# A change to a kernel

A Trainium2 kernel in raw Bass. Each change is traced through the code before it is run; then its result is given, and at the end why.

## The inputs

From the reference program:

~~~python
D_MODEL = 1024
BATCH = 1
SEQ = 1024
DEPTH = 2
DEC_BATCH = 1
DEC_SEQ = 512
PAST_LEN = 128
GRID_W = 64
Q_BLOCK = 128
EPS = 1e-6
ROPE_THETA = 10000.0
NEG_INF = -1e30
A_HEADS = 8
A_HEAD_DIM = 64
DILATED_CONFIGS = ((128, 1), (512, 4), (2048, 16))
MLA_HEADS = 8
MLA_Q_RANK = 256
MLA_KV_RANK = 128
MLA_NOPE_DIM = 64
MLA_ROPE_DIM = 32
MLA_V_DIM = 64
C_HEADS = 16
C_KV_HEADS = 4
C_HEAD_DIM = 64
A_WIDTH = A_HEADS * A_HEAD_DIM
B_WIDTH = MLA_HEADS * MLA_V_DIM
AB_WIDTH = A_WIDTH + B_WIDTH
SPLIT_AB = list(np.cumsum([A_WIDTH, A_WIDTH, A_WIDTH, MLA_Q_RANK, MLA_KV_RANK, MLA_ROPE_DIM]))
IN_AB = 3 * A_WIDTH + MLA_Q_RANK + MLA_KV_RANK + MLA_ROPE_DIM + AB_WIDTH
C_WIDTH = C_HEADS * C_HEAD_DIM
C_KV_WIDTH = C_KV_HEADS * C_HEAD_DIM
SPLIT_C = list(np.cumsum([C_WIDTH, C_KV_WIDTH, C_KV_WIDTH]))
IN_C = C_WIDTH + 2 * C_KV_WIDTH + C_WIDTH
N_EVEN_LAYERS = (DEPTH + 1) // 2
N_ODD_LAYERS = DEPTH // 2
kernel_name = "hybrid_dilated_mla_axial_gqa_encoder"
def setup_inputs(seed: int = 0) -> dict:
    key = jax.random.key(seed)
    ks = jax.random.split(key, 16)
    def w(k, shape, fan_in):
        return jax.random.normal(k, shape, jnp.float32) * (fan_in ** -0.5)
    def gain(k, shape):
        return 1.0 + 0.05 * jax.random.normal(k, shape, jnp.float32)
    return {
        "x_prompt": jax.random.normal(ks[0], (BATCH, SEQ, D_MODEL), jnp.float32),
        "x_sample": jax.random.normal(ks[1], (DEC_BATCH, DEC_SEQ, D_MODEL), jnp.float32),
        "norm_pre": gain(ks[2], (DEPTH, D_MODEL)),
        "norm_post": gain(ks[3], (DEPTH, D_MODEL)),
        "w_in_ab": w(ks[4], (N_EVEN_LAYERS, D_MODEL, IN_AB), D_MODEL),
        "mla_q_norm": gain(ks[5], (N_EVEN_LAYERS, MLA_Q_RANK)),
        "w_uq": w(ks[6], (N_EVEN_LAYERS, MLA_Q_RANK, MLA_HEADS * (MLA_NOPE_DIM + MLA_ROPE_DIM)), MLA_Q_RANK),
        "mla_kv_norm": gain(ks[7], (N_EVEN_LAYERS, MLA_KV_RANK)),
        "w_ukv": w(ks[8], (N_EVEN_LAYERS, MLA_KV_RANK, MLA_HEADS * (MLA_NOPE_DIM + MLA_V_DIM)), MLA_KV_RANK),
        "w_out_ab": w(ks[9], (N_EVEN_LAYERS, AB_WIDTH, D_MODEL), AB_WIDTH),
        "w_in_c": w(ks[10], (N_ODD_LAYERS, D_MODEL, IN_C), D_MODEL),
        "c_q_norm": gain(ks[11], (N_ODD_LAYERS, C_HEAD_DIM)),
        "c_k_norm": gain(ks[12], (N_ODD_LAYERS, C_HEAD_DIM)),
        "w_out_c": w(ks[13], (N_ODD_LAYERS, C_WIDTH, D_MODEL), C_WIDTH),
    }
def setup_inputs(seed=0):
    import zlib
    import numpy as np
    out = dict(_drawn_inputs(seed))
    spreads = {}
    factors = {'mla_q_norm': 3.33}
    for name, (base, spread) in spreads.items():
        noise = np.random.default_rng([zlib.crc32(name.encode()), seed]).standard_normal(out[name].shape)
        drawn = base * np.exp(spread * noise) if base else spread * noise
        out[name] = __import__('jax').numpy.asarray(drawn.astype(out[name].dtype))
    for name, factor in factors.items():
        out[name] = (out[name] * factor).astype(out[name].dtype)
    return out
~~~

## The kernel

This version passes the check below. Parts that the changes do not touch are left out, as marked.

~~~python
# ... lines 1 to 3 stand in the diff
F32 = mybir.dt.float32
F32R = mybir.dt.float32r
ALU = mybir.AluOpType
ACT = mybir.ActivationFunctionType
AX_X = mybir.AxisListType.X
P = 128
D = 1024
KT = D // P
SEQ, DEC = 1024, 512
T = SEQ + DEC
CH = 512
NC = T // CH
TT = T // P
EPS = 1e-6
HD = 64
ROPE = 32
BOWN, BCROSS, BLOW = 896, 192, 384
BW = BOWN + 2 * BCROSS
# ... lines 22 to 25 left out
def wait_count(eng, sem, value):
    if isinstance(value, int) and value <= 0:
        return
    eng.wait_ge(sem, value)
# ... lines 30 to 39 left out
class Arena:
    def __init__(self, nc):
        self.nc, self.sems = nc, []
    def sem(self, name):
        self.sems.append(self.nc.alloc_semaphore(name=name))
        return self.sems[-1]
# ... lines 46 to 49 left out
    def scope(self):
        return Scope(self.nc)
class Scope(ExitStack):
# ... lines 53 to 55 left out
    def sb(self, name, shape, dtype=F32):
        return self.enter_context(self.nc.sbuf_tensor(name, shape, dtype))
    def both(self, name, shape):
# ... lines 59 to 64 stand in the diff
    tiles = [("latent", t) for t in range(3)] + [("rope key", 0)] + [("qA", t) for t in range(4)] + [
        ("kA", t) for t in range(4)]
    gates = [("gate", t) for t in range(KT)]
    W = [("x", t, 8, D) for t in range(12)] + [("values", u % 4, 2, D) for u in range(8)] + [
        ("uq", 0, 2, D), ("uq rope", 0, 2, 512), ("ukv", 0, 1, D)] + [("x", 12 + t, 8, D) for t in range(8)]
    V0, L0, G0 = 12, 20, 23
    U = [(tiles[t], t, c) for c in range(NC) for t in range(2)]
# ... lines 72 to 82 left out
    for n, (_, w, _) in enumerate(U):
# ... lines 84 to 95 left out
    LAG = 4
# ... lines 97 to 102 left out
    place = {n: i for i, n in enumerate(order)}
    late = [n for n in order if kind[n] in ("qA", "kA") or n in ropes]
# ... lines 105 to 112 left out
    x_in = [[ar.sem(f"e_x_in{c}_{k}") for k in range(0, KT, 2)] for c in range(NC)]
    x_hi, x_sq, x_sum, x_lo_v, x_lo_p = (ar.sem(f"e_x_{n}") for n in ("hi", "sq", "sum", "lo_v", "lo_p"))
    total, deviation, rstd_ready = ar.sem("e_total"), ar.sem("e_deviation"), ar.sem("e_rstd")
    tok_ready, tok_done = ar.sem("e_tok_ready"), ar.sem("e_tok_done")
    raw_in = [ar.sem(f"e_raw_in{i}") for i in range(2)]
    w_mul, w_hi, w_lo, v_used = (ar.sem(f"e_w_{n}") for n in ("mul", "hi", "lo", "v_used"))
    mm_done, acc_read = ar.sem("e_mm_done"), ar.sem("e_acc_read")
    l_sq, l_add, l_norm, l_hi, l_lo = (ar.sem(f"e_l_{n}") for n in ("sq", "add", "norm", "hi", "lo"))
# ... lines 121 to 127 left out
        XH = sc.sb("e_XH", [P, KT, T], F32R)
        XF, XL = sc.both("e_XL", [P, KT, T])
        LF, LL = sc.both("e_LL", [P, 3, T])
        LH = sc.sb("e_LH", [P, 3, T], F32R)
        rstd = sc.sb("e_rstd", [P, T])
# ... lines 133 to 141 left out
        sq = [sc.sb(f"e_sq{i}", [P, CH]) for i in range(2)]
# ... lines 143 to 145 left out
        acc = sc.banks("e_acc", 6)
        ssb = sc.banks("e_ssb", 2)
        sums = [ssb[:, i * CH:(i + 1) * CH] for i in range(2)]
        block = sc.enter_context(nc.Block())
        def cols(c):
            return slice(c * CH, (c + 1) * CH)
# ... lines 152 to 184 left out
            def load_x(c):
                for k in range(0, KT, 2):
                    sp.dma_start(XF[:, k:k + 2, cols(c)],
                                 A["xT"].rearrange("(k p) t -> p k t", p=P)[:, k:k + 2, cols(c)]
                                 ).then_inc(x_in[c][k // 2], 16)
# ... lines 190 to 249 left out
            def low_weights(w):
                pool.wait_ge(w_hi, w + 1)
                pool.wait_ge(w_mul, w + 1)
                width = W[w][3]
                nc.gpsimd.tensor_tensor(wl[w % 2][:, 0:width], raw[w % 2][:, 0:width],
                                        wh[w % 2][:, 0:width].bitcast(F32), ALU.subtract).then_inc(w_lo, 1)
# ... lines 256 to 298 left out
            def square_sum(i, x):
                wait_count(pe, deviation, i - 1)
                nc.tensor.matmul(sums[i % 2], ones[:], x, start=True, stop=True).then_inc(total, 1)
# ... lines 302 to 384 left out
            def high_weights(w):
                act.wait_ge(w_mul, w + 1)
                if w >= 2 and W[w - 2][0] == "values" and W[w - 2][1] < 3:
                    act.wait_ge(v_used, (w - 2 - V0) // 4 * 3 + W[w - 2][1] + 1)
                elif w >= 2:
                    act.wait_ge(mm_done, last_unit[w - 2] + 1)
                nc.scalar.activation(wh[w % 2][:, 0:W[w][3]], raw[w % 2][:, 0:W[w][3]], ACT.Copy).then_inc(w_hi, 1)
# ... lines 392 to 487 left out
            def reciprocal(i, x):
                dve.wait_ge(deviation, i + 1)
                nc.vector.reciprocal(x, x).then_inc(rstd_ready, 1)
# ... lines 491 to 534 left out
            def low(n):
                i, r = place[n], rows(n)
                out = sl[stage_of(i)][r, :]
                dve.wait_ge(hi_done, i + 1)
                if n in ropes:
                    dve.wait_ge(r_sum, ropes.index(n) + 1)
                    full = ta[ropes.index(n) % 3][r, :]
                else:
                    dve.wait_ge(acc_read, n + 1)
                    full = out
                nc.vector.tensor_tensor(out.bitcast(F32R), full, sh[stage_of(i)][r, :], ALU.subtract
                                        ).then_inc(lo_done, 1)
# ... lines 547 to 588 left out
def inner(nc, ar, S, A, ones, epst, gain):
    V0 = 12
    tiles = [("gate", t) for t in range(2)] + [("qC", t) for t in range(8)] + [("kC", t) for t in range(2)]
    late_gates = [("gate", t) for t in range(2, KT)]
    W = [("x", 10 + t, 8, D) for t in range(2)] + [("x", t, 8, D) for t in range(10)] + [
        ("values", u, 2, 512) for u in range(4)] + [("x", 12 + t, 8, D) for t in range(6)]
    U = [(tiles[t], t, c) for c in range(NC) for t in range(2)]
# ... lines 596 to 605 left out
    for n, (_, w, _) in enumerate(U):
# ... lines 607 to 617 left out
    x_in = [[ar.sem(f"n_x_in{c}_{k}") for k in range(0, KT, 2)] for c in range(NC)]
    x_hi, x_sq, x_sum, x_lo_v, x_lo_p = (ar.sem(f"n_x_{n}") for n in ("hi", "sq", "sum", "lo_v", "lo_p"))
    total, deviation, rstd_ready = ar.sem("n_total"), ar.sem("n_deviation"), ar.sem("n_rstd")
    tok_ready, tok_done = ar.sem("n_tok_ready"), ar.sem("n_tok_done")
    raw_in = [ar.sem(f"n_raw_in{i}") for i in range(2)]
    w_mul, w_hi, w_lo, v_used = (ar.sem(f"n_w_{n}") for n in ("mul", "hi", "lo", "v_used"))
    mm_done, acc_read = ar.sem("n_mm_done"), ar.sem("n_acc_read")
    q_sq, q_sum, q_log, q_rstd = (ar.sem(f"n_q_{n}") for n in ("sq", "sum", "log", "rstd"))
# ... lines 626 to 631 left out
    with ar.scope() as sc:
        XH = sc.sb("n_XH", [P, KT, T], F32R)
        XF, XL = sc.both("n_XL", [P, KT, T])
        rstd = sc.sb("n_rstd", [P, T])
# ... lines 636 to 646 left out
        sq = [sc.sb(f"n_sq{i}", [P, CH]) for i in range(2)]
# ... lines 648 to 650 left out
        acc = sc.banks("n_acc", 6)
        ssb = sc.banks("n_ssb", 2)
        sums = [ssb[:, i * CH:(i + 1) * CH] for i in range(2)]
        block = sc.enter_context(nc.Block())
        def cols(c):
            return slice(c * CH, (c + 1) * CH)
# ... lines 657 to 671 left out
            def load_x(c):
                for k in range(0, KT, 2):
                    sp.dma_start(XF[:, k:k + 2, cols(c)],
                                 S["X1"].rearrange("(k p) t -> p k t", p=P)[:, k:k + 2, cols(c)]
                                 ).then_inc(x_in[c][k // 2], 16)
# ... lines 677 to 729 left out
            def low_weights(w):
                pool.wait_ge(w_hi, w + 1)
                pool.wait_ge(w_mul, w + 1)
                width = W[w][3]
                nc.gpsimd.tensor_tensor(wl[w % 2][:, 0:width], raw[w % 2][:, 0:width],
                                        wh[w % 2][:, 0:width].bitcast(F32), ALU.subtract).then_inc(w_lo, 1)
# ... lines 736 to 770 left out
            def square_sum(i, x):
                wait_count(pe, deviation, i - 1)
                nc.tensor.matmul(sums[i % 2], ones[:], x, start=True, stop=True).then_inc(total, 1)
# ... lines 774 to 845 left out
            def high_weights(w):
                act.wait_ge(w_mul, w + 1)
                if w >= 2 and W[w - 2][0] == "values" and W[w - 2][1] < 3:
                    act.wait_ge(v_used, W[w - 2][1] + 1)
                elif w >= 2:
                    act.wait_ge(mm_done, last_unit[w - 2] + 1)
                nc.scalar.activation(wh[w % 2][:, 0:W[w][3]], raw[w % 2][:, 0:W[w][3]], ACT.Copy).then_inc(w_hi, 1)
# ... lines 853 to 925 left out
        def _(dve):
# ... lines 927 to 981 left out
            def low(n):
                i = qk.index(n)
                dve.wait_ge(r_norm, i + 1)
                dve.wait_ge(hi_done, i + 1)
                nc.vector.tensor_tensor(sl[stage_of(n)][:].bitcast(F32R), ta[i % 3][:], sh[stage_of(n)][:], ALU.subtract
                                        ).then_inc(lo_done, 1)
# ... lines 988 to 990 left out
            for n in range(N):
# ... lines 992 to 998 left out
                if n - 2 in qk and n < v0:
                    low(n - 2)
                if n in (4, 8):
                    prepare(n // 2 - 2)
# ... lines 1003 to 1009 stand in the diff
    LAG = 3
    SLOW_HI, SLOW_LO = (3, 5), (4, 8)
    NA = sum(x[0] == "a" for x in heads)
    stacked = [x[0] != "b" for x in heads]
# ... lines 1014 to 1018 left out
    unit0 = [sum(n_units[:h]) for h in range(NH + 1)]
# ... lines 1020 to 1022 left out
        at, n = [], [0, 0]
# ... lines 1024 to 1039 left out
    def side_of(t, side, sample):
        n = 256 if sample else CH
# ... lines 1042 to 1047 stand in the diff
    in_k3 = [ar.sem(f"{tag}_in_k3{i}") for i in range(2)]
    in_v = [ar.sem(f"{tag}_in_v{i}") for i in range(2)]
    const_in, const_set = ar.sem(f"{tag}_const_in"), ar.sem(f"{tag}_const_set")
    s_ready, e_done, pv_done = (ar.sem(f"{tag}_{n}") for n in ("s_ready", "e_done", "pv_done"))
    p_hi = (ar.sem(f"{tag}_p_hi_act"), ar.sem(f"{tag}_p_hi_dve"))
    p_lo = (ar.sem(f"{tag}_p_lo_pool"), ar.sem(f"{tag}_p_lo_dve"))
    m_ready, m_done, m_both = (ar.sem(f"{tag}_{n}") for n in ("m_ready", "m_done", "m_both"))
    mt_ready, aug_done = ar.sem(f"{tag}_mt"), ar.sem(f"{tag}_aug")
    o_prompt, o_sample = ar.sem(f"{tag}_o_prompt"), ar.sem(f"{tag}_o_sample")
# ... lines 1057 to 1074 stand in the diff
        MS = sc.sb(f"{tag}_MS", [P, NQ, 2])
# ... lines 1076 to 1089 stand in the diff
            o = BOWN + (1 - side) * BCROSS + 32 - P * m
            return t[:, o + v0:o + v1]
        SA = sc.banks(f"{tag}_SA", 2)
        SM = sc.banks(f"{tag}_SM", 2)
# ... lines 1094 to 1099 stand in the diff
        def keys(h):
            k = key_of[h]
            return KA[k % 3], KB[k % 2], VH[k % 2], VL[k % 2]
        def used(t, h, s):
            if h >= NA:
                return t[:]
            if s < 2:
# ... lines 1107 to 1112 stand in the diff
                    [(BD[:], A["bias_dist"]), (BL_[:], A["bias_count"]), (slope[:], A["slopes"])] if NA else []):
                sp.dma_start(dst, src).then_inc(const_in, 16)
            def rows(name, part, i, n):
                return S[name, part][i * n:(i + 1) * n, :]
            def load_max(h):
                kind, i = heads[h][0:2]
                q, k = Q1[h % 3], key_of[h]
                sp.dma_start(q[0:HD, :].bitcast(F32), rows("q" + kind.upper(), "hi", i, HD)).then_inc(in_q[h % 3], 16)
# ... lines 1121 to 1150 left out
            def load_values(h):
                kind, i = heads[h][0:2]
                b = key_of[h] % 2
# ... lines 1154 to 1159 stand in the diff
            load_max(1)
            for h in range(NH + 1):
                if 1 <= h:
                    sp.wait_ge(s_ready, NS * h)
# ... lines 1164 to 1167 left out
                if h == 0 and h + 1 < NH:
                    load_rest(1)
                    if new_key[1]:
# ... lines 1171 to 1176 stand in the diff
                        load_values(h + 1)
                    sp.wait_ge(o_prompt, h)
                    row = heads[h - 1][2]
                    b = (h - 1) % 2
                    sp.dma_start(S["O"][row * HD:(row + 1) * HD, 0:SEQ], OB[b][:, 0:SEQ]).then_inc(st_prompt[b], 16)
                if h < NH:
# ... lines 1183 to 1191 stand in the diff
            return (u - NQ) // 2 * P, (u - NQ) % 2 * CH
        def pair_max_of(u):
            i, cross = u // 2, u % 2
            side, m, sample = (i // 2, i % 2, True) if u < 8 else ((i - NQ) // 4, (i - NQ) % 4, False)
# ... lines 1196 to 1198 left out
        def _(pe):
# ... lines 1200 to 1332 left out
            for g in range(G):
# ... lines 1334 to 1344 left out
                if s == 0:
# ... lines 1346 to 1353 stand in the diff
            if NA:
                act.wait_ge(const_in, 16 * n_const)
                nc.scalar.activation(identr[:], ident[:], ACT.Copy).then_inc(const_set, 1)
            def invert(h, prompt):
                act.wait_ge(pv_done, NS * h + (NS if prompt else 2))
                wait_count(act, o_prompt if prompt else o_sample, h)
                r = RZ[:, 0:SEQ] if prompt else RZ[:, SEQ:T]
# ... lines 1361 to 1366 stand in the diff
                act.wait_ge(s_ready, g + 1)
                wait_count(act, pv_done, g - 3)
                nc.scalar.activation(used(PF[p], h, s), used(SA, h, s), ACT.Exp).then_inc(e_done, 1)
                if s not in SLOW_HI:
                    act.wait_ge(e_done, g + 1)
                    nc.scalar.activation(used(PH[p], h, s), used(PF[p], h, s), ACT.Copy).then_inc(p_hi[0], 1)
                if s == 3 and h > 0:
# ... lines 1374 to 1380 stand in the diff
                nc.vector.memset(KB[b][HD:P, :].bitcast(F32), 1.0).then_inc(const_set, 1)
# ... lines 1382 to 1385 left out
            def bias(h):
                wait_count(dve, s_ready, NS * (h - 2))
# ... lines 1388 to 1417 left out
            def both(h):
                dve.wait_ge(m_done, unit0[h + 1])
                wait_count(dve, mt_ready, 2 * h)
                nc.vector.tensor_tensor(M[:, 0:NP], MH[:, :, 0], MH[:, :, 1], ALU.max).then_inc(m_both, 1)
            def augment(h, prompt):
                dve.wait_ge(mt_ready, 2 * h + prompt + 1)
                wait_count(dve, s_ready, NS * (h - 1))
                n, t0 = (NP, 0) if prompt else (NQ, SEQ)
# ... lines 1426 to 1429 left out
                ).then_inc(aug_done, 1)
            def low(g):
                on, n = hi_at[g]
                p = g % 4
                dve.wait_ge(p_hi[on], n)
# ... lines 1435 to 1440 stand in the diff
                wait_count(dve, (st_prompt if prompt else st_sample)[b], 16 * (h // 2))
                c = slice(0, SEQ) if prompt else slice(SEQ, T)
                out, x, r = OB[b][:, c], (OP if prompt else OS)[0:HD, :], RZ[:, c]
# ... lines 1444 to 1446 left out
                nc.vector.tensor_tensor(out, x, r, ALU.mult).then_inc(o_prompt if prompt else o_sample, 1)
# ... lines 1448 to 1460 left out
            for g in range(G):
# ... lines 1462 to 1485 left out
                if s == 1 and h + 1 < NA:
# ... lines 1487 to 1493 stand in the diff
                pool.wait_ge(b_hi, h + 1)
                pool.wait_ge(b_sum, h + 1)
# ... lines 1496 to 1501 stand in the diff
                h, s = g // NS, g % NS
                if s not in SLOW_LO:
                    on, n = hi_at[g]
                    p = g % 4
                    pool.wait_ge(p_hi[on], n)
                    nc.gpsimd.tensor_tensor(used(PL[p], h, s), used(PF[p], h, s), used(PH[p], h, s).bitcast(F32),
# ... lines 1508 to 1694 stand in the diff
        return nc.dram_tensor(name, shape, F32, kind="Internal").ap()
    S = {"O": scratch("att_out", [32 * HD, T]),
         "X1": scratch("x_mid", [D, T]),
         "gate0": scratch("silu_gate0", [D, T]), "gate1": scratch("silu_gate1", [D, T])}
    for part in ("hi", "lo"):
        for name, shape in (("qA", [512, T]), ("kA", [512, T]), ("vA", [8, P, TT, HD]),
                            ("qB", [512, T]), ("qrB", [256, T]), ("kB", [512, T]), ("krB", [ROPE, T]), ("vB", [8, P, TT, HD]),
                            ("qC", [1024, T]), ("kC", [256, T]), ("vC", [4, P, TT, HD])):
            S[name, part] = scratch(f"{name}_{part}", shape)
    with ar.scope() as sc:
        ones = sc.sb("ones", [P, P])
        epst = sc.sb("epst", [P, 1])
        gpre = [sc.sb(f"gpre{l}", [P, KT]) for l in range(2)]
        gpost = [sc.sb(f"gpost{l}", [P, KT]) for l in range(2)]
# ... lines 1709 to 1724 stand in the diff
        @block.sync
        def _(sp):
            for l in range(2):
                sp.dma_start(gpre[l][:], A["gpre"][l]).then_inc(g_in, 16)
                sp.dma_start(gpost[l][:], A["gpost"][l]).then_inc(g_in, 16)
            sp.wait_ge(g_in, 64)
        @block.vector
        def _(dve):
            nc.vector.memset(ones[:], 1.0).then_inc(c_set, 1)
            nc.vector.memset(epst[:], EPS).then_inc(c_set, 1)
            dve.wait_ge(c_set, 2)
# ... lines 1736 to 1795 left out
    A = {k: nc.dram_tensor(f"in_{k}", v.shape, mybir.dt.from_np(v.dtype), kind="ExternalInput").ap()
         for k, v in arrays.items()}
    A["yT"] = nc.dram_tensor("yT", (D, T), F32, kind="ExternalOutput").ap()
# ... lines 1799 to 1802 left out
~~~

## The check

Each version is built for the chip and then run in the instruction-level simulator with its race detector on. The run must end, and the outputs must be finite and agree with the reference within bounds. A version can fail by a data race, a semaphore race, a deadlock, NaN or inf, wrong values, a read of memory that it has not written, or a refusal by the build. The simulator fills memory that was never written with NaN and refuses most reads of bytes that still belong to an earlier tile. The race detector takes semaphore waits and drains, with what follows from them, as order. Queue order serves between TensorE's matmuls and transposes, except in the row-tile case below; on another engine it does not order a compute instruction's write after an earlier compute instruction's read, whatever the distance. It also counts as data races, when nothing orders them, two engines on one PSUM bank and 32-partition quadrant, reads included; two matmuls from different row tiles of one tiling mode into one bank and quadrant; and two Pool instructions in which different Q7 cores both read or both write the same 16 partitions, the cores being counted from each operand's start partition. A wait on an engine's compute instruction covers its earlier compute instructions. Most reads of SBUF or PSUM bytes last written under another tensor's name are refused, padding included.

## Change 1, to the kernel above

~~~diff
--- before.py
+++ after.py
@@ -1,3 +1,4 @@
+import itertools
 from contextlib import ExitStack
 import concourse.bass as bass
 from concourse import mybir
@@ -59,6 +60,10 @@
         offset = (self.nc.sbuf_base + 31) // 32 * 32
         plain = self.sb(name, shape)
         return plain, self.nc.alloc_sbuf_tensor_at(f"{name}_r", shape, F32R, offset=offset)
+    def here(self):
+        return (self.nc.sbuf_base + 31) // 32 * 32
+    def at(self, name, shape, dtype, offset):
+        return self.nc.alloc_sbuf_tensor_at(name, shape, dtype, offset=offset)
     def banks(self, name, count):
         return self.enter_context(self.nc.psum_tensor(name, [P, count * CH], F32))
 def entry(nc, ar, S, A, ones, epst, gain):
@@ -1003,7 +1008,7 @@
                 if n == v0 - 1:
                     dve.wait_ge(tok_ready, 1)
                     nc.vector.tensor_copy(rtok[:], bank(v0 + 4)[:, 0:TT]).then_inc(tok_done, 1)
-def attention(nc, ar, tag, A, S, heads):
+def attention(nc, ar, l, tag, A, S, heads, gpost, ones, epst, xin, xout):
     NH, NS = len(heads), 10
     G = NH * NS
     NP, NQ = SEQ // P, DEC // P
@@ -1042,6 +1047,14 @@
         t0 = (SEQ if sample else 0) + n * side
         return t[:, t0:t0 + n]
     hi_at, lo_at = counts(SLOW_HI), counts(SLOW_LO)
+    ORDER = (2, 0, 1)
+    NB, NG, EARLY = 5, 4, 6
+    LAST = NH - 1
+    gate_slot = {(LAST - 1, 3): 0, (LAST - 1, 5): 1, (LAST - 1, 7): 2, (LAST - 1, 9): 3,
+                 (LAST, 1): 4, (LAST, 3): 5, (LAST, 5): 6}
+    def gated_before(h, s, slots):
+        h, s = (h, s - slots) if s >= slots else (h - 1, s - slots + NS)
+        return gate_slot.get((h, s))
     in_q = [ar.sem(f"{tag}_in_q{i}") for i in range(3)]
     in_k = [ar.sem(f"{tag}_in_k{i}") for i in range(3)]
     in_q3 = [ar.sem(f"{tag}_in_q3{i}") for i in range(2)]
@@ -1057,18 +1070,31 @@
     z_log, z_inv = ar.sem(f"{tag}_z_log"), ar.sem(f"{tag}_z_inv")
     st_prompt = [ar.sem(f"{tag}_st_prompt{i}") for i in range(2)]
     st_sample = [ar.sem(f"{tag}_st_sample{i}") for i in range(2)]
+    w_in = [ar.sem(f"{tag}_w_in{t}") for t in range(KT)]
+    w_hi, w_lo = ar.sem(f"{tag}_w_hi"), ar.sem(f"{tag}_w_lo")
+    x_in = [ar.sem(f"{tag}_x_in_{n}") for n in ("sample", "sample6", "sample7", "0a", "0b", "1")]
+    g_in = [ar.sem(f"{tag}_g_in{i}") for i in range(NG)]
+    x_gated, x_hi, x_lo = (ar.sem(f"{tag}_x_{n}") for n in ("gated", "hi", "lo"))
+    acc_ready, y_raw, y_sq, y_added = (ar.sem(f"{tag}_{n}") for n in ("acc_ready", "y_raw", "y_sq", "y_added"))
+    sum_ready, y_log, y_rstd = (ar.sem(f"{tag}_{n}") for n in ("sum_ready", "y_log", "y_rstd"))
+    res_in = [ar.sem(f"{tag}_res_in{i}") for i in range(2)]
+    y_scaled, y_ready, y_out = (ar.sem(f"{tag}_{n}") for n in ("y_scaled", "y_ready", "y_out"))
     if NA:
         b_hi, b_sum, b_lo = ar.sem(f"{tag}_b_hi"), ar.sem(f"{tag}_b_sum"), ar.sem(f"{tag}_b_lo")
     with ar.scope() as sc:
+        at_q = sc.here()
         Q1 = [sc.sb(f"{tag}_Q1{i}", [P, T], F32R) for i in range(3)]
         KA = [sc.sb(f"{tag}_KA{i}", [P, T], F32R) for i in range(3)]
         Q3 = [sc.sb(f"{tag}_Q3{i}", [P, T], F32R) for i in range(2)]
         KB = [sc.sb(f"{tag}_KB{i}", [P, T], F32R) for i in range(2)]
+        at_v = sc.here()
         VH = [sc.sb(f"{tag}_VH{i}", [P, TT, 2 * HD], F32R) for i in range(2)]
         VL = [sc.sb(f"{tag}_VL{i}", [P, TT, HD], F32R) for i in range(2)]
+        at_p = sc.here()
         PF = [sc.sb(f"{tag}_PF{i}", [P, 2 * CH]) for i in range(4)]
         PH = [sc.sb(f"{tag}_PH{i}", [P, 2 * CH], F32R) for i in range(4)]
         PL = [sc.sb(f"{tag}_PL{i}", [P, 2 * CH], F32R) for i in range(4)]
+        at_o = sc.here()
         OB = [sc.sb(f"{tag}_OB{i}", [HD, T]) for i in range(2)]
         RZ = sc.sb(f"{tag}_RZ", [HD, T])
         MH = sc.sb(f"{tag}_MH", [P, NP, 2])
@@ -1076,14 +1102,45 @@
         M = sc.sb(f"{tag}_M", [P, 2 * AUG])
         ident = sc.sb(f"{tag}_ident", [P, P])
         negsel = sc.sb(f"{tag}_negsel", [AUG, AUG, P])
+        at_x = sc.here()
+        XF, XL, XH, Y, WF, WL, WH = [], [], [], [], [], [], []
+        wide = (P, KT, CH)
+        for j, (low, high) in enumerate(((None, None), (at_p, at_p + 16384), (at_p + 32768, at_v))):
+            plain, rounded = (sc.both(f"{tag}_XL{j}", wide) if low is None else
+                              (sc.at(f"{tag}_XF{j}", wide, F32, low), sc.at(f"{tag}_XL{j}", wide, F32R, low)))
+            XF.append(plain)
+            XL.append(rounded)
+            XH.append(sc.sb(f"{tag}_XH{j}", wide, F32R) if high is None else sc.at(f"{tag}_XH{j}", wide, F32R, high))
+        for j, place in enumerate((at_o, at_x, at_x + 16384)):
+            Y.append(sc.at(f"{tag}_Y{j}", wide, F32, place))
+        early = [at_q + o for o in (6144, 10240, 14336, 24576, 28672, 32768, 36864, 49152)]
+        late = [at_q + o for o in (0, 18432, 43008, 55296)]
+        for t in range(KT):
+            if t < 2:
+                plain, rounded = sc.both(f"{tag}_WL{t}", [P, D])
+                WH.append(sc.sb(f"{tag}_WH{t}", [P, D], F32R))
+            else:
+                low, high = early[2 * (t - 2):2 * (t - 1)] if t < EARLY else late[2 * (t - EARLY):2 * (t - EARLY + 1)]
+                plain, rounded = sc.at(f"{tag}_WF{t}", [P, D], F32, low), sc.at(f"{tag}_WL{t}", [P, D], F32R, low)
+                WH.append(sc.at(f"{tag}_WH{t}", [P, D], F32R, high))
+            WF.append(plain)
+            WL.append(rounded)
+        G_ = [sc.sb(f"{tag}_G{i}", [P, CH]) for i in range(NG)]
+        R = [sc.at(f"{tag}_res{i}", [P, CH], F32, at_q + o) for i, o in enumerate((40960, 53248))]
+        sq = [sc.at(f"{tag}_sq{i}", [P, CH], F32, at_q + o) for i, o in enumerate((4096, 22528))]
+        sq_sum = sc.at(f"{tag}_sq_sum", [P, CH], F32, at_q + 47104)
+        rstd = sc.at(f"{tag}_rstd", [P, CH], F32, at_q + 59392)
         if NA:
-            identr = sc.sb(f"{tag}_identr", [P, P], F32R)
-            BD, BL_ = sc.sb(f"{tag}_BD", [P, BW]), sc.sb(f"{tag}_BL", [P, BW])
-            slope = sc.sb(f"{tag}_slope", [P, 8])
-            BF = sc.sb(f"{tag}_BF", [P, BLOW])
-            BS = sc.sb(f"{tag}_BS", [P, 2 * CH])
-            Bhi = [sc.sb(f"{tag}_Bhi{i}", [P, BW], F32R) for i in range(3)]
-            Blo = [sc.sb(f"{tag}_Blo{i}", [P, BLOW], F32R) for i in range(2)]
+            place = itertools.accumulate((0, 512, 4 * BW, 4 * BW, 32, 4 * BLOW, 4096, 4 * BW, 4 * BW, 4 * BW, 4 * BLOW),
+                                         initial=at_x)
+            place = list(place)[1:]
+            identr = sc.at(f"{tag}_identr", [P, P], F32R, place[0])
+            BD, BL_ = (sc.at(f"{tag}_{n}", [P, BW], F32, place[1 + i]) for i, n in enumerate(("BD", "BL")))
+            slope = sc.at(f"{tag}_slope", [P, 8], F32, place[3])
+            BF = sc.at(f"{tag}_BF", [P, BLOW], F32, place[4])
+            BS = sc.at(f"{tag}_BS", [P, 2 * CH], F32, place[5])
+            Bhi = [sc.at(f"{tag}_Bhi{i}", [P, BW], F32R, place[6 + i]) for i in range(3)]
+            Blo = [sc.at(f"{tag}_Blo{i}", [P, BLOW], F32R, place[9 + i]) for i in range(2)]
         def own_bias(t, m, n):
             return t[:, 384 - P * m:384 - P * m + n]
         def cross_bias(t, side, m, v0, v1):
@@ -1094,6 +1151,8 @@
         OP = sc.banks(f"{tag}_OP", 2)
         OS = sc.banks(f"{tag}_OS", 1)
         MT = sc.banks(f"{tag}_MT", 1)
+        acc = [SM[:, 0:CH], SM[:, CH:2 * CH], SA[:, 0:CH], SA[:, CH:2 * CH], OS[:]]
+        sums = MT
         block = sc.enter_context(nc.Block())
         n_const = 5 if NA else 2
         n_set = 6 if NA else 5
@@ -1107,6 +1166,14 @@
                 return t[:].rearrange("p (x n) -> p x n", x=2)[:, :, 0:416]
             v0, v1 = near((s - 2) % 4, False)
             return t[:, 0:CH + v1 - v0]
+        def cols(c):
+            return slice(c * CH, (c + 1) * CH)
+        def stages():
+            for period in range(NC + 1):
+                g, a, p = (j if 0 <= j < NC else None for j in (period + 1, period, period - 1))
+                for t in range(KT + 2):
+                    live = t < KT
+                    yield (t, g if live else None, a if live else None, p)
         @block.sync
         def _(sp):
             for dst, src in [(ident[:], A["ident"]), (negsel[:], A["negsel"])] + (
@@ -1154,6 +1221,24 @@
                 vi = i // 4 if kind == "c" else i
                 for t, part in ((VH, "hi"), (VL, "lo")):
                     sp.dma_start(t[b][:, :, 0:HD].bitcast(F32), S["v" + kind.upper(), part][vi]).then_inc(in_v[b], 16)
+            def load_w(t):
+                sp.dma_start(WF[t][:], A[f"w_out{l}"][t]).then_inc(w_in[t], 16)
+            def load_gate(n):
+                c, t = ORDER[n // KT], n % KT
+                sp.dma_start(G_[n % NG][:], S[f"gate{l}"][t * P:(t + 1) * P, cols(c)]).then_inc(g_in[n % NG], 16)
+            def load_x(i, j, t0, t1):
+                rows = S["O"][16 * l * HD:16 * l * HD + D, cols(ORDER[j])].rearrange("(k p) t -> p k t", p=P)
+                sp.dma_start(XF[j][:, t0:t1, :], rows[:, t0:t1, :]).then_inc(x_in[i], 16)
+            def stored_sample(heads):
+                for b in range(2):
+                    sp.wait_ge(st_sample[b], 16 * (heads // 2))
+            def load_res(m):
+                c, t = ORDER[m // KT], m % KT
+                sp.dma_start(R[m % 2][:], xin[t * P:(t + 1) * P, cols(c)]).then_inc(res_in[m % 2], 16)
+            def store(m):
+                j, t = m // KT, m % KT
+                sp.dma_start(xout[t * P:(t + 2) * P, cols(ORDER[j])].rearrange("(k p) t -> p k t", p=P),
+                             Y[j][:, t:t + 2, :]).then_inc(y_out, 16)
             load_max(0)
             load_rest(0)
             load_values(0)
@@ -1171,6 +1256,24 @@
                         load_values(1)
                 if h >= 1 and h + 1 < NH:
                     load_rest(h + 1)
+                if h == LAST - 1:
+                    stored_sample(12)
+                    load_x(0, 0, 0, 6)
+                    for n in range(NG):
+                        load_gate(n)
+                    load_w(0)
+                    load_w(1)
+                if h == LAST:
+                    for n in range(NG, KT):
+                        sp.wait_ge(x_gated, n - NG + 1)
+                        load_gate(n)
+                    stored_sample(14)
+                    load_x(1, 0, 6, 7)
+                    for t in range(2, EARLY):
+                        load_w(t)
+                if h == NH:
+                    for t in range(EARLY, KT):
+                        load_w(t)
                 if h >= 1:
                     sp.wait_ge(pv_done, NS * h)
                     if h + 1 < NH and new_key[h + 1]:
@@ -1183,9 +1286,32 @@
                     sp.wait_ge(o_sample, h + 1)
                     row, b = heads[h][2], h % 2
                     sp.dma_start(S["O"][row * HD:(row + 1) * HD, SEQ:T], OB[b][:, SEQ:T]).then_inc(st_sample[b], 16)
+            stored_sample(NH)
+            load_x(2, 0, 7, 8)
+            for n in range(KT, KT + NG):
+                sp.wait_ge(x_gated, n - NG + 1)
+                load_gate(n)
             for b in range(2):
                 sp.wait_ge(st_prompt[b], 16 * (NH // 2))
-                sp.wait_ge(st_sample[b], 16 * (NH // 2))
+            load_x(3, 1, 0, 4)
+            load_x(4, 1, 4, KT)
+            load_res(0)
+            load_x(5, 2, 0, KT)
+            for t, g, a, p in stages():
+                if g is not None and g * KT + t + NG < NC * KT:
+                    n = g * KT + t + NG
+                    sp.wait_ge(x_gated, n - NG + 1)
+                    load_gate(n)
+                if p is not None and t >= 2:
+                    m = p * KT + t - 2
+                    wait_count(sp, y_ready, m)
+                    if m + 1 < NC * KT:
+                        load_res(m + 1)
+                    if m % 2 == 0 and m > 0:
+                        store(m - 2)
+            sp.wait_ge(y_ready, NC * KT)
+            store(NC * KT - 2)
+            sp.wait_ge(y_out, 16 * NC * KT // 2)
         def max_of(u):
             if u < NQ:
                 return SEQ + u * P, SEQ
@@ -1346,8 +1472,41 @@
                     transpose_max(h, 1)
                 for u in units[some:]:
                     max_unit(h + 1, u)
-            for g in range(G - LAG, G):
+            def product(j, t):
+                n = j * KT + t
+                if t == 0:
+                    pe.wait_ge(x_lo, (j + 1) * KT)
+                if n == 0:
+                    pe.wait_ge(m_done, unit0[NH])
+                if n == 2:
+                    pe.wait_ge(e_done, G)
+                if n == 4:
+                    pe.wait_ge(o_sample, NH)
+                if j == 0:
+                    pe.wait_ge(w_lo, t + 1)
+                wait_count(pe, y_sq, n - NB + 1)
+                for k in range(KT):
+                    ks = slice(k * P, (k + 1) * P)
+                    xh, xl = XH[j][:, k, :], XL[j][:, k, :]
+                    for i, (w, y) in enumerate(((WH, xh), (WH, xl), (WL, xh))):
+                        mm = nc.tensor.matmul(acc[n % NB], w[t][:, ks], y, start=(k + i == 0),
+                                              stop=(k == KT - 1 and i == 2))
+                mm.then_inc(acc_ready, 1)
+            def square_sum(j):
+                if j == 0:
+                    pe.wait_ge(aug_done, 2 * NH)
+                wait_count(pe, y_log, j)
+                pe.wait_ge(y_added, (j + 1) * (KT - 1))
+                nc.tensor.matmul(sums[:], ones[:], sq_sum[:], start=True, stop=True).then_inc(sum_ready, 1)
+            for g in range(G - LAG, G - 1):
                 pv(g)
+            product(0, 0)
+            pv(G - 1)
+            for t, g, a, p in stages():
+                if a is not None and (a, t) != (0, 0):
+                    product(a, t)
+                if t == 0 and p is not None:
+                    square_sum(p)
         @block.scalar
         def _(act):
             nc.scalar.preload_act_table_set("natural_log_exp_and_others")
@@ -1361,6 +1520,19 @@
                 nc.scalar.activation(r, OP[HD:P, :] if prompt else OS[HD:P, :], ACT.Ln).then_inc(z_log, 1)
                 act.wait_ge(z_log, 2 * h + prompt + 1)
                 nc.scalar.activation(r, r, ACT.Exp, scale=-1.0).then_inc(z_inv, 1)
+            def high(n):
+                j, t = n // KT, n % KT
+                act.wait_ge(x_gated, n + 1)
+                nc.scalar.activation(XH[j][:, t, :], XF[j][:, t, :], ACT.Copy).then_inc(x_hi, 1)
+            def high_weights(t):
+                act.wait_ge(w_in[t], 16)
+                nc.scalar.activation(WH[t][:], WF[t][:], ACT.Copy).then_inc(w_hi, 1)
+            def deviation(j):
+                act.wait_ge(sum_ready, j + 1)
+                wait_count(act, y_scaled, j * KT)
+                nc.scalar.activation(rstd[:], sums[:], ACT.Ln, bias=epst[:], scale=1.0 / D).then_inc(y_log, 1)
+                act.wait_ge(y_log, j + 1)
+                nc.scalar.activation(rstd[:], rstd[:], ACT.Exp, scale=-0.5).then_inc(y_rstd, 1)
             for g in range(G):
                 h, s = g // NS, g % NS
                 p = g % 4
@@ -1374,7 +1546,35 @@
                     invert(h - 1, 1)
                 if s == 5:
                     invert(h, 0)
+                n = gated_before(h, s, 1)
+                if n is not None:
+                    high(n)
+                if (h, s) in ((LAST, 2), (LAST, 4)):
+                    high_weights(s // 2 - 1)
+            high(KT - 1)
+            high_weights(2)
+            high_weights(3)
             invert(NH - 1, 1)
+            for t, g, a, p in stages():
+                if a == 0 and t + 4 < KT:
+                    high_weights(t + 4)
+                if g is not None:
+                    high(g * KT + t)
+                if a is not None:
+                    n = a * KT + t
+                    act.wait_ge(acc_ready, n + 1)
+                    if a == 0 and t in (0, 3):
+                        act.wait_ge(st_prompt[t // 3], 16 * (NH // 2))
+                        act.wait_ge(st_sample[t // 3], 16 * (NH // 2))
+                    if a == 0 and t == 6:
+                        act.wait_ge(o_prompt, NH)
+                    nc.scalar.activation(Y[a][:, t, :], acc[n % NB], ACT.Copy).then_inc(y_raw, 1)
+                    wait_count(act, y_added, a * (KT - 1) + max(t - 2, 0))
+                    if t == 0 and a > 0:
+                        act.wait_ge(sum_ready, a)
+                    nc.scalar.activation((sq[t % 2] if t else sq_sum)[:], acc[n % NB], ACT.Square).then_inc(y_sq, 1)
+                if t == 0 and p is not None:
+                    deviation(p)
         @block.vector
         def _(dve):
             for b in range(2):
@@ -1435,6 +1635,17 @@
                 h, s = g // NS, g % NS
                 nc.vector.tensor_tensor(used(PL[p], h, s), used(PF[p], h, s), used(PH[p], h, s).bitcast(F32),
                                         ALU.subtract).then_inc(p_lo[1], 1)
+            def gate(n):
+                j, t = n // KT, n % KT
+                if n in (0, 6, 7, 8, 12, 16):
+                    dve.wait_ge(x_in[(0, 6, 7, 8, 12, 16).index(n)], 16)
+                dve.wait_ge(g_in[n % NG], 16 * (n // NG + 1))
+                nc.vector.tensor_tensor(XF[j][:, t, :], XF[j][:, t, :], G_[n % NG][:], ALU.mult).then_inc(x_gated, 1)
+            def low_part(n):
+                j, t = n // KT, n % KT
+                dve.wait_ge(x_hi, n + 1)
+                nc.vector.tensor_tensor(XL[j][:, t, :], XF[j][:, t, :], XH[j][:, t, :].bitcast(F32), ALU.subtract
+                                        ).then_inc(x_lo, 1)
             def normalise(h, prompt):
                 b, n = h % 2, 2 * h + prompt + 1
                 dve.wait_ge(z_inv, n)
@@ -1487,7 +1698,36 @@
                     both_sample(h + 1)
                 if s == NS - 1 and h + 1 < NH:
                     both(h + 1)
+                n = gated_before(h, s, 2)
+                if n is not None:
+                    low_part(n)
+                if (h, s) in gate_slot:
+                    gate(gate_slot[h, s])
+            gate(KT - 1)
+            low_part(KT - 1)
             normalise(NH - 1, 1)
+            for t, g, a, p in stages():
+                if g is not None:
+                    n = g * KT + t
+                    gate(n)
+                    if t > 0:
+                        low_part(n - 1)
+                    if t == KT - 1:
+                        low_part(n)
+                if p is not None and t >= 2:
+                    m = p * KT + t - 2
+                    y = Y[p][:, t - 2, :]
+                    if t == 2:
+                        dve.wait_ge(y_rstd, p + 1)
+                    nc.vector.tensor_tensor(y, y, rstd[:], ALU.mult).then_inc(y_scaled, 1)
+                    dve.wait_ge(y_scaled, m + 1)
+                    dve.wait_ge(res_in[m % 2], 16 * (m // 2 + 1))
+                    nc.vector.scalar_tensor_tensor(out=y, in0=y, scalar=gpost[:, t - 2:t - 1], in1=R[m % 2][:],
+                                                   op0=ALU.mult, op1=ALU.add).then_inc(y_ready, 1)
+                if a is not None and t > 0:
+                    dve.wait_ge(y_sq, a * KT + t + 1)
+                    wait_count(dve, y_added, a * (KT - 1) + t - 1)
+                    nc.vector.tensor_tensor(sq_sum[:], sq_sum[:], sq[t % 2][:], ALU.add).then_inc(y_added, 1)
         @block.gpsimd
         def _(pool):
             def bias_low(h):
@@ -1496,6 +1736,9 @@
                 wait_count(pool, s_ready, NS * (h - 1))
                 nc.gpsimd.tensor_tensor(Blo[h % 2][:], BF[:], Bhi[h % 3][:, 256:256 + BLOW].bitcast(F32), ALU.subtract
                                         ).then_inc(b_lo, 1)
+            def low_weights(t):
+                pool.wait_ge(w_hi, t + 1)
+                nc.gpsimd.tensor_tensor(WL[t][:], WF[t][:], WH[t][:].bitcast(F32), ALU.subtract).then_inc(w_lo, 1)
             if NA:
                 bias_low(0)
             for g in range(G):
@@ -1508,187 +1751,10 @@
                                             ALU.subtract).then_inc(p_lo[0], 1)
                 if s == 4 and h + 1 < NA:
                     bias_low(h + 1)
-def output_projection(nc, ar, l, S, A, Y, gpost, ones, epst, xin, xout):
-    tag = f"o{l}"
-    row0 = 16 * l
-    NB = 5
-    w_in = [ar.sem(f"{tag}_w_in{t}") for t in range(KT)]
-    w_hi, w_lo = ar.sem(f"{tag}_w_hi"), ar.sem(f"{tag}_w_lo")
-    o_in = [ar.sem(f"{tag}_o_in{n}") for n in ("0a", "0b", "1", "2")]
-    g_in = [ar.sem(f"{tag}_g_in{i}") for i in range(2)]
-    o_gated = ar.sem(f"{tag}_o_gated")
-    x_hi, x_lo = ar.sem(f"{tag}_x_hi"), ar.sem(f"{tag}_x_lo")
-    acc_ready, y_sq, y_added = ar.sem(f"{tag}_acc_ready"), ar.sem(f"{tag}_y_sq"), ar.sem(f"{tag}_y_added")
-    y_raw = ar.sem(f"{tag}_y_raw")
-    sum_ready, sd_ready = ar.sem(f"{tag}_sum_ready"), ar.sem(f"{tag}_sd_ready")
-    rstd_ready = ar.sem(f"{tag}_rstd_ready")
-    res_in = [ar.sem(f"{tag}_res_in{i}") for i in range(2)]
-    y_scaled, y_ready, y_out = ar.sem(f"{tag}_y_scaled"), ar.sem(f"{tag}_y_ready"), ar.sem(f"{tag}_y_out")
-    YF, YR = Y
-    with ar.scope() as sc:
-        WH = sc.sb(f"{tag}_WH", [P, KT, D], F32R)
-        WF, WL = sc.both(f"{tag}_WL", [P, KT, D])
-        XH = [sc.sb(f"{tag}_XH{i}", [P, KT, CH], F32R) for i in range(2)]
-        EF, ER = sc.both(f"{tag}_extra", [P, KT, CH])
-        G = [sc.sb(f"{tag}_G{i}", [P, CH]) for i in range(2)]
-        R = [sc.sb(f"{tag}_res{i}", [P, CH]) for i in range(2)]
-        sq = [sc.sb(f"{tag}_sq{i}", [P, CH]) for i in range(2)]
-        sq_sum = sc.sb(f"{tag}_sq_sum", [P, CH])
-        rstd = sc.sb(f"{tag}_rstd", [P, CH])
-        acc = sc.banks(f"{tag}_acc", NB)
-        sums = sc.banks(f"{tag}_sums", 1)
-        block = sc.enter_context(nc.Block())
-        def cols(c):
-            return slice(c * CH, (c + 1) * CH)
-        def low(c, as_f32r=False):
-            if c == NC - 1:
-                return (ER if as_f32r else EF)[:]
-            return (YR if as_f32r else YF)[:, :, cols(c + 1)]
-        def stages():
-            for period in range(-1, NC + 1):
-                g, a, p = (c if 0 <= c < NC else None for c in (period + 1, period, period - 1))
-                for t in range(KT + 2):
-                    live = t < KT
-                    yield (period, t, g if live else None, a if live else None, p)
-        @block.sync
-        def _(sp):
-            def load_o(i, c, k0, k1):
-                sp.dma_start(low(c)[:, k0:k1, :],
-                             S["O"][row0 * HD:row0 * HD + D, cols(c)].rearrange("(k p) t -> p k t", p=P)[:, k0:k1, :]
-                             ).then_inc(o_in[i], 16)
-            def load_gate(n):
-                c, k = n // KT, n % KT
-                sp.dma_start(G[n % 2][:], S[f"gate{l}"][k * P:(k + 1) * P, cols(c)]).then_inc(g_in[n % 2], 16)
-            def load_w(t):
-                sp.dma_start(WF[:, t, :], A[f"w_out{l}"][t]).then_inc(w_in[t], 16)
-            def load_res(m):
-                c, k = m // KT, m % KT
-                sp.dma_start(R[m % 2][:], xin[k * P:(k + 1) * P, cols(c)]).then_inc(res_in[m % 2], 16)
-            def store(m):
-                c, k = m // KT, m % KT
-                sp.dma_start(xout[k * P:(k + 2) * P, cols(c)].rearrange("(k p) t -> p k t", p=P),
-                             YF[:, k:k + 2, cols(c)]).then_inc(y_out, 16)
-            load_o(0, 0, 0, KT // 2)
-            load_gate(0)
-            load_gate(1)
-            load_o(1, 0, KT // 2, KT)
-            load_w(0)
-            load_w(1)
-            for period, t, g, a, p in stages():
-                if g is not None:
-                    n = g * KT + t
-                    sp.wait_ge(o_gated, n + 1)
-                    if n + 2 < NC * KT:
-                        load_gate(n + 2)
-                if period == -1 and t + 2 < KT:
-                    load_w(t + 2)
-                if period == -1 and t == KT:
-                    load_o(2, 1, 0, KT)
-                    load_res(0)
-                    load_o(3, 2, 0, KT)
-                if p is not None and t >= 2:
-                    m = p * KT + t - 2
-                    wait_count(sp, y_ready, m)
-                    if m + 1 < NC * KT:
-                        load_res(m + 1)
-                    if m % 2 == 0 and m > 0:
-                        store(m - 2)
-            sp.wait_ge(y_ready, NC * KT)
-            store(NC * KT - 2)
-            sp.wait_ge(y_out, 16 * NC * KT // 2)
-        @block.gpsimd
-        def _(pool):
-            for t in range(KT):
-                pool.wait_ge(w_hi, t + 1)
-                nc.gpsimd.tensor_tensor(WL[:, t, :], WF[:, t, :], WH[:, t, :].bitcast(F32), ALU.subtract
-                                        ).then_inc(w_lo, 1)
-        @block.tensor
-        def _(pe):
-            def square_sum(c):
-                wait_count(pe, sd_ready, c)
-                pe.wait_ge(y_added, (c + 1) * (KT - 1))
-                nc.tensor.matmul(sums[:], ones[:], sq_sum[:], start=True, stop=True).then_inc(sum_ready, 1)
-            for period, t, g, a, p in stages():
-                if a is not None:
-                    n = a * KT + t
-                    if t == 0:
-                        pe.wait_ge(x_lo, (a + 1) * KT)
-                    if a == 0:
-                        pe.wait_ge(w_lo, t + 1)
-                    wait_count(pe, y_sq, n - NB + 1)
-                    for k in range(KT):
-                        ks = slice(k * P, (k + 1) * P)
-                        xh, xl = XH[a % 2][:, k, :], low(a, True)[:, k, :]
-                        for j, (w, y) in enumerate(((WH, xh), (WH, xl), (WL, xh))):
-                            mm = nc.tensor.matmul(acc[:, cols(n % NB)], w[:, t, ks], y, start=(k + j == 0),
-                                                  stop=(k == KT - 1 and j == 2))
-                    mm.then_inc(acc_ready, 1)
-                if t == 0 and p is not None:
-                    square_sum(p)
-        @block.scalar
-        def _(act):
-            def high_weights(t):
-                act.wait_ge(w_in[t], 16)
-                nc.scalar.activation(WH[:, t, :], WF[:, t, :], ACT.Copy).then_inc(w_hi, 1)
-            def deviation(c):
-                act.wait_ge(sum_ready, c + 1)
-                wait_count(act, y_ready, c * KT)
-                nc.scalar.activation(rstd[:], sums[:], ACT.Sqrt, bias=epst[:], scale=1.0 / D).then_inc(sd_ready, 1)
-            for period, t, g, a, p in stages():
-                if period == 0 and t < KT - 2:
-                    high_weights(t + 2)
-                if g is not None:
-                    act.wait_ge(o_gated, g * KT + t + 1)
-                    wait_count(act, acc_ready, (g - 1) * KT)
-                    nc.scalar.activation(XH[g % 2][:, t, :], low(g)[:, t, :], ACT.Copy).then_inc(x_hi, 1)
-                if period == -1 and t in (KT - 2, KT - 1):
-                    high_weights(t - (KT - 2))
-                if a is not None:
-                    n = a * KT + t
-                    act.wait_ge(acc_ready, n + 1)
-                    nc.scalar.activation(YF[:, t, cols(a)], acc[:, cols(n % NB)], ACT.Copy).then_inc(y_raw, 1)
-                    wait_count(act, y_added, a * (KT - 1) + max(t - 2, 0))
-                    if t == 0 and a > 0:
-                        act.wait_ge(sum_ready, a)
-                    nc.scalar.activation((sq[t % 2] if t else sq_sum)[:], acc[:, cols(n % NB)], ACT.Square
-                                         ).then_inc(y_sq, 1)
-                if t == 0 and p is not None:
-                    deviation(p)
-        @block.vector
-        def _(dve):
-            def low_part(n):
-                c, k = n // KT, n % KT
-                dve.wait_ge(x_hi, n + 1)
-                nc.vector.tensor_tensor(low(c, True)[:, k, :], low(c)[:, k, :], XH[c % 2][:, k, :].bitcast(F32),
-                                        ALU.subtract).then_inc(x_lo, 1)
-            for period, t, g, a, p in stages():
-                if g is not None:
-                    n = g * KT + t
-                    x_ = low(g)[:, t, :]
-                    if t == 0 or n == KT // 2:
-                        dve.wait_ge(o_in[(0 if t == 0 else 1) if g == 0 else g + 1], 16)
-                    dve.wait_ge(g_in[n % 2], 16 * (n // 2 + 1))
-                    nc.vector.tensor_tensor(x_, x_, G[n % 2][:], ALU.mult).then_inc(o_gated, 1)
-                    if t > 0:
-                        low_part(n - 1)
-                    if t == KT - 1:
-                        low_part(n)
-                if t == 1 and p is not None:
-                    dve.wait_ge(sd_ready, p + 1)
-                    nc.vector.reciprocal(rstd[:], rstd[:]).then_inc(rstd_ready, 1)
-                    dve.wait_ge(rstd_ready, p + 1)
-                if p is not None and t >= 2:
-                    m = p * KT + t - 2
-                    y = YF[:, t - 2, cols(p)]
-                    nc.vector.tensor_tensor(y, y, rstd[:], ALU.mult).then_inc(y_scaled, 1)
-                    dve.wait_ge(y_scaled, m + 1)
-                    dve.wait_ge(res_in[m % 2], 16 * (m // 2 + 1))
-                    nc.vector.scalar_tensor_tensor(out=y, in0=y, scalar=gpost[:, t - 2:t - 1], in1=R[m % 2][:],
-                                                   op0=ALU.mult, op1=ALU.add).then_inc(y_ready, 1)
-                if a is not None and t > 0:
-                    dve.wait_ge(y_sq, a * KT + t + 1)
-                    wait_count(dve, y_added, a * (KT - 1) + t - 1)
-                    nc.vector.tensor_tensor(sq_sum[:], sq_sum[:], sq[t % 2][:], ALU.add).then_inc(y_added, 1)
+                if (h, s) in ((LAST, 4), (LAST, 8)):
+                    low_weights(s // 4 - 1)
+            for t in range(2, KT):
+                low_weights(t)
 def build_trunk(nc, A):
     ar = Arena(nc)
     def scratch(name, shape):
@@ -1709,16 +1775,12 @@
         set_up(nc, ar, ones, epst, gpre, gpost, A)
         consts = (ones, epst, A)
         entry(nc, ar, S, A, ones, epst, gpre[0])
-        attention(nc, ar, "ab", A, S, [("a", i, i) for i in range(8)] + [("b", i, 8 + i) for i in range(8)])
         ar.recycle()
-        with ar.scope() as s1:
-            Y = s1.both("Y0", [P, KT, T])
-            output_projection(nc, ar, 0, S, A, Y, gpost[0], ones, epst, A["xT"], S["X1"])
+        attention(nc, ar, 0, "ab", A, S, [("a", i, i) for i in range(8)] + [("b", i, 8 + i) for i in range(8)],
+                  gpost[0], ones, epst, A["xT"], S["X1"])
         inner(nc, ar, S, A, ones, epst, gpre[1])
         ar.recycle()
-        attention(nc, ar, "c", A, S, [("c", i, 16 + i) for i in range(16)])
-        with ar.scope() as s1:
-            output_projection(nc, ar, 1, S, A, s1.both("Y1", [P, KT, T]), gpost[1], ones, epst, S["X1"], A["yT"])
+        attention(nc, ar, 1, "c", A, S, [("c", i, 16 + i) for i in range(16)], gpost[1], ones, epst, S["X1"], A["yT"])
 def set_up(nc, ar, ones, epst, gpre, gpost, A):
     g_in, c_set = ar.sem("g_in"), ar.sem("c_set")
     with nc.Block() as block:
~~~

### Trace

1. Hunks in order.
 - `import itertools`.
 - `Scope` gains `here()` (sbuf_base rounded up to 32) and `at()` (a tensor at a fixed offset).
 - `attention` takes `l, gpost, ones, epst, xin, xout`. It gains ORDER (2, 0, 1), NB 5, NG 4, `gate_slot`, `gated_before`, and 30-odd semaphores.
 - SBUF gains XF/XL/XH, Y, WF/WL/WH, G_, R, sq, sq_sum and rstd, partly over Q1..KB, VH/VL, PF/PH/PL and OB/RZ. The NA tensors move to `at_x`.
 - PSUM: `acc` aliases SM, SA, OS; `sums` aliases MT.
 - SP, PE, ACT, DVE and Pool get the projection's work, started during the last two heads.
 - `output_projection` goes. In `build_trunk`, `ar.recycle()` now stands before the first attention.

2. Space map. With T=1536, a [P,T] tile is 6144 B. From at_q: Q1 at 0, 6144, 12288; KA at 18432, 24576, 30720; Q3 at 36864, 43008; KB at 49152, 55296; end 61440 = at_v. VH is 12·128·4 = 6144 each, VL 3072 each, so 18432 and at_p = 79872. PF, PH and PL are 16384 each, 49152 in all, so at_o = 129024. OB 12288 and RZ 6144 make 18432; MH and MS follow (64+32), then M, ident 512 and negsel AUG·512. AUG is not printed. `at_x` is about 147.5 KB plus 512·AUG. From at_x: XL0 16384, XH0 16384, WL0, WH0, WL1, WH1 4096 each, G_ 4·2048 = 8192, total 57344. The NA tensors take 512+5120+5120+32+1536+4096+3·5120+2·1536 = 34848, inside 57344. With AUG about 12, 129024+18432+96+96+512+6144 = 154304, plus 57344 = 211648, plus ones 512 and gains about 128, gives about 212300 against about 208 KiB. AUG's value is left out and the margin is under 1 KiB, so the sum cannot be closed. M is `2 * AUG` wide while `M[:, 0:NP]` holds 8 and the sample half 4, so AUG is 8 with NP=8: M 64, negsel 4096, total about 209.5 KB, which leaves about 3 KB. It fits on that reading.

3. Do NA tensors at at_x overlap live early tiles? XL0 spans at_x+0..16384, XH0 ..32768, WL0 32768..36864, WH0 36864... The NA tensors reach 34848. `accumulate((0, 512, ...), initial=at_x)[1:]` yields at_x, at_x+512, at_x+5632, at_x+10752, 10784, 12320, 16416, 21536, 26656, 31776, 33312: identr, BD, BL, slope, BF, BS, Bhi×3, Blo×2, as indexed. In "ab", NA=8 and b heads 8..15 follow. load_x(0,0,...) is issued at h = LAST-1 = 14 on SP, after `sp.wait_ge(s_ready, NS * h)` = 140. The PE readers of Bhi/Blo/identr are score matmuls of heads 0..7, covered by s_ready. BF, BD and BL are read by DVE and Pool before their bias matmuls, which PE waited for. XF0 is written only by the `load_x` DMAs and DVE; the order follows through s_ready.

4. Which heads fill S["O"] rows? Row block 6·128 rows are heads 0..11 for t 0..5. `stored_sample(12)` waits 16·6 on both st_sample: heads 0..11 stored. At SP h=14, sample stores up to h=13 have been issued, so no deadlock on SP's own queue. At h=15, `stored_sample(14)` waits 7 stores per b: heads 0..13 issued. Slot 6 is heads 12, 13: right. Afterwards `stored_sample(16)` and t=7. Could a later store meet these waits? At h=14 seven stores per parity have been issued (heads 0..13), so a wait for 96 with 112 in flight can be met by increments of the seventh store while the sixth is unfinished. The Trainium skill's DMA page says two DMAs in flight on one semaphore can do that. Are they both in flight? DVE `normalise(h)` waits `st_sample[b], 16 * (h // 2)` before writing OB[b] for head h, so the head-12 store is issued only after o_sample 13, which follows st_sample[0] >= 96. Thus the sixth completes first. Closed.

5. SP against gates. At h=14 gates 0..3 load into G_ 0..3. At h=15 `for n in range(4, 8)`: `x_gated >= n-3`, i.e. 1..4. Gate slots 0..3 run on DVE in head 14, steps 3, 5, 7, 9, before head 15's steps. SP at h=15 waits s_ready 150 first, and then x_gated 4. SP blocked there delays the rest of h=15: wait pv_done 150, o_prompt 15, the store of head 14, o_sample 16, the store of 15. DVE's gates 0..3 need x_in[0] (from h=14, sent before) and g_in: no cycle. Gates 4, 5 at (15,1), (15,3) need G loads 4 and 5, sent at x_gated 1 and 2. Slot 6 at (15,5) needs x_in[1], which SP issues after `stored_sample(14)`: st_sample for heads 12 and 13, both issued by SP at h=12 and h=13. Fine. Step (14,3) needs x_in[0], sent by SP at h=14 after s_ready 140; PE reaches 140 without DVE's head-14 step 3. Before it SP waits pv_done 130 and o_prompt 13 at h=13: earlier. The left-out lines 1164 to 1167 sit between and cannot be checked.

6. ACT `high(n)` at `gated_before(h, s, 1)`: slot key (14,3) is found at (14,4); x_gated 1 from DVE (14,3). DVE low_part at (14,5) needs x_hi. DVE (14,3) needs p_hi or s_ready no later than head 14 step 3 or so, ACT (14,4) comes after. For key (14,9), ACT sees it at (15,0): `s=0 < 1`, so (14, 9). DVE sees it at (15,1). Key (15,5) gives ACT (15,6), DVE (15,7). Each slot gets exactly one high and one low_part: n=0..6. Then `high(7)`, `gate(7)`, `low_part(7)`. Counts run in order.

7. High of ACT at (15,6) waits x_gated 7, DVE gate 6 at (15,5). DVE at (15,5) may wait on ACT p_hi for g of 155 or fewer, done earlier in ACT's order. The DVE lag lines 1462 to 1485 are left out; no later need is seen.
 Final: ACT high(7) waits x_gated 8 = DVE gate(7), needing x_in[2], sent by SP after stored_sample(16). That needs SP's store of head 15's sample part, after `o_sample >= 16`, DVE's `normalise(15, 0)`, needing z_inv from ACT `invert(15, 0)`. ACT's loop at s==5 does `invert(h, 0)`: it waits pv_done 15·10+2 = 152, so sample values finish at step 1. DVE's sample normalise is in the loop. Closes. `normalise(15,1)` on DVE waits ACT's `invert(15,1)`, after high(7) and high_weights(2), (3): w_in[2], [3] were loaded at h=15. No cycle. SP at h=16 loads w 4..7 first (no wait) then `pv_done >= 160`, `o_prompt >= 15`, and stores head 15? In the code `sp.wait_ge(o_prompt, h)` with h=16 needs DVE normalise(15,1), which SP waits on at h=16, *before* `stored_sample(NH)` and `load_x(2,...)`. The block `if h >= 1:` with h == NH holds `sp.wait_ge(pv_done, 160)`, `sp.wait_ge(o_prompt, 16)` and the prompt store. DVE order: `gate(KT - 1)`, `low_part(KT - 1)`, `normalise(NH - 1, 1)`. gate(7) waits `x_in[2]` (n=7 is index 2). x_in[2] comes from `load_x(2, 0, 7, 8)` after SP's loop `for h in range(NH + 1)`. So is it SP waiting o_prompt 16 while DVE waits x_in[2]?

8. Check of that cycle. `wait_ge(o_prompt, h)`: o_prompt is incremented once per normalise(h, 1). normalise(0..14, 1) gives 15. At h=16 SP needs 16, given only by normalise(15, 1), which is after gate(7) on DVE's in-order queue. ACT cannot help, since its `high(KT - 1)` stands before `invert(NH - 1, 1)` and waits x_gated 8, which is the same gate(7). The chain is therefore:
 - SP at h=16 sits at `sp.wait_ge(o_prompt, h)` with o_prompt at 15.
 - DVE sits at `dve.wait_ge(x_in[...index(n)], 16)` for n=7, x_in[2] at 0.
 - ACT sits at `act.wait_ge(x_gated, n + 1)` with x_gated at 7.
 Step 7's "closes" was wrong to look only at o_sample; the prompt wait comes earlier on SP.

9. Is there an escape? Could the h=16 trip be guarded? The wait is in `if h >= 1:`, with `row = heads[h - 1][2]`, and `for h in range(NH + 1)` exists so that h=16 stores head 15's prompt part. `stored_sample(NH)` is indented at the level of the `for`, after the last `if h < NH:` body. Is x_in[2] incremented elsewhere? load_x(2, ...) appears once; load_x(0, ...) and load_x(1, ...) go to x_in[0] and x_in[1]. Is normalise(15, 1) called elsewhere? In the main loop the prompt part normalised would be that of the head before (ACT's `if s == 3 and h > 0: invert(h - 1, 1)`), so z_inv for head 15's prompt comes only from the tail call `invert(NH - 1, 1)`. No other path raises o_prompt to 16. The wait cycle holds on every schedule.

10. Early weight places before the hang. At h=15, w 2..5 land at 6144, 10240, 14336, 24576, 28672, 32768, 36864, 49152. Head 15 uses Q1[0] 0..6144, KA[0] 18432..24576, Q3[1] 43008..49152 and KB[1] 55296..61440 (key 15, or key 3 in "c"). None overlaps, and head 14's reads are behind `s_ready >= 150`. The late four lie in those tiles and load after s_ready 160. No race seen here.

11. PSUM. acc[0] is SM bank 0, behind `m_done >= unit0[NH]`; acc[2] is in SA, behind `e_done >= G`; acc[4] is OS, behind `o_sample >= NH`; sums is MT, behind `aug_done >= 2 * NH`. `product(0, 0)` waits x_lo 8, which needs low_part(7) after gate(7), and it precedes `pv(G - 1)` on PE's queue. So pv(159) also waits on gate(7), and with it SP's `sp.wait_ge(pv_done, NS * h)` = 160 at h=16. This is a second closing of the same cycle, met one SP line earlier than o_prompt.

12. Weighing. Space comes to about 209.5 KB on the AUG = 8 reading, so a build refusal is less likely. The overlays examined are ordered. The certain fault is at the end of the first attention: SP cannot issue `load_x(2, 0, 7, 8)` until pv_done is 160 and o_prompt is 16, and both need gate(7), which needs that load. Forecast: a hang, at the tail of attention "ab".

Verdict before the run: it deadlocks (chance of passing: 4 in 100).

### Result

The version deadlocked.

~~~text
DeadlockException: Deadlock detected!
simulate(): machine quiescent with 14 timeline(s) still parked — deadlock:
  Core 0: DVE waits for SP, SP waits for PE, PE waits for DVE.
  Core 0: DVE is stuck at I-11083 (EventSemaphore, just before kernel.py:1643): ab_x_in_sample7 (Sem146) is 0 and must be >= 16. SP I-4496 (DMACopy, kernel.py:1231) would add 16, but comes 3 instructions after I-4492, where SP is stuck.
  Core 0: SP is stuck at I-4492 (EventSemaphore, just before kernel.py:1284): ab_pv_done (Sem116) is 159 and must be >= 160.
~~~

## Trying a fix

Steps 8 and 11 found this cycle: SP holds at `ab_pv_done` 159 of 160, while DVE's gate(7) needs `ab_x_in_sample7`, still 0. The repair issues `load_x(2, 0, 7, 8)` before that SP wait; head 15's sample store was already issued at `h` 15.

~~~diff
--- before.py
+++ after.py
@@ -1275,4 +1275,6 @@
                     for t in range(EARLY, KT):
                         load_w(t)
+                    stored_sample(NH)
+                    load_x(2, 0, 7, 8)
                 if h >= 1:
                     sp.wait_ge(pv_done, NS * h)
@@ -1287,6 +1289,4 @@
                     row, b = heads[h][2], h % 2
                     sp.dma_start(S["O"][row * HD:(row + 1) * HD, SEQ:T], OB[b][:, SEQ:T]).then_inc(st_sample[b], 16)
-            stored_sample(NH)
-            load_x(2, 0, 7, 8)
             for n in range(KT, KT + NG):
                 sp.wait_ge(x_gated, n - NG + 1)
~~~

At `h == NH` all 16 sample stores have been issued, so `stored_sample(NH)` counts 128 on each parity without PE's last product. Then gate(7), `x_lo` 8, product(0, 0) and pv(159) follow, and SP goes on. Counts and space stay unchanged. The projection's tail never ran, so an overlay race or another wait there could surface; the printed orders of OB, PF, VH and the late weights look closed, which leaves the odds good. Chance of passing: 80 in 100.

The patched version passed the check.

The passing run confirms that the deadlock is gone and that the overlays and waits of the projection's tail hold in simulation; the patched version was not run on a chip. The patch cures the fault: the load no longer stands behind the waits that need it. It gives up no part of the change and keeps the `stored_sample(NH)` guard. Moving `pv(G - 1)` ahead of `product(0, 0)` alone would leave step 8's `o_prompt` cycle.

## Why change 1 failed

Each queue runs in program order, and a wait blocks everything behind it. A load that feeds one queue must therefore not stand behind a wait that needs this queue's own later work, directly or through another queue. The rule is in the code and the message.

A chip would hang too, since the waits are semaphore waits in the program; not run there. The kernel before the change ran the projection as a later block, so no attention instruction waited for it.

The trace in hindsight. Step 11 decided it, with the wait that SP meets first. Step 8's cycle through `o_prompt` is real but stands behind that wait, so SP never reached it, and step 8's line that SP sits at `sp.wait_ge(o_prompt, h)` is false; the patched version removes both.

Step 7's "No cycle." and "Closes." are false, and step 8 withdraws them. Step 7's "SP at h=16 loads w 4..7 first" is also false: `range(EARLY, KT)` with EARLY = 6 gives weights 6 and 7, and 4 and 5 were loaded at h = 15; this does not touch the cycle.

Step 2 rested on a guess, AUG = 8, as the value is left out; that the simulation ran settles the space doubt. The race closings in steps 3, 10 and 11 are not settled by the deadlocked run, but the patched version passed with them.

To carry over. When work of a following phase is placed ahead of the last instruction of the present one, follow its inputs back to the load and check that the loading queue issues that load before any wait that needs that last instruction.
